# A change to a kernel

A Trainium2 kernel in raw Bass. Each change is traced through the code before it is run; then its result is given, and at the end why.

## The inputs

From the reference program:

~~~python
D_MODEL = 1024
BATCH = 1
SEQ = 2048
DEPTH = 1
PLE_DIM = 256
RWKV_HEADS = 8
RWKV_HEAD_DIM = 64
RWKV_WIDTH = RWKV_HEADS * RWKV_HEAD_DIM
DECAY_LORA = 64
AAA_LORA = 64
MV_LORA = 32
GATE_LORA = 128
LNX_EPS = 64e-5
SWA_Q_HEADS = 8
SWA_KV_HEADS = 2
SWA_HEAD_DIM = 64
SWA_GROUP = SWA_Q_HEADS // SWA_KV_HEADS
SWA_WIDTH = SWA_Q_HEADS * SWA_HEAD_DIM
SWA_KV_WIDTH = SWA_KV_HEADS * SWA_HEAD_DIM
WINDOW = 128
BLOCK = 128
ATTN_SCALE = 1.0 / math.sqrt(SWA_HEAD_DIM)
REL_BUCKETS = 32
REL_MAX_DIST = 128
MIX_WIDTH = RWKV_WIDTH + SWA_WIDTH
D_FF = 4 * D_MODEL
NORM_EPS = 1e-6
RWKV_COLS = 3 * RWKV_WIDTH + DECAY_LORA + AAA_LORA + GATE_LORA
SWA_COLS = SWA_WIDTH + 2 * SWA_KV_WIDTH
IN_COLS = RWKV_COLS + SWA_COLS
kernel_name = "hymba_rwkv7_swa_sink_hybrid"
_drawn_inputs = setup_inputs
def setup_inputs(seed: int = 0) -> dict:
    key = jax.random.key(seed)
    ks = iter(jax.random.split(key, 40))
    f32 = jnp.float32
    def nrm(shape, scale):
        return jax.random.normal(next(ks), shape, f32) * scale
    def gain(shape):
        return 1.0 + nrm(shape, 0.05)
    L, Lm1 = DEPTH, DEPTH - 1
    return {
        "x": nrm((BATCH, SEQ, D_MODEL), 1.0),
        "p": nrm((DEPTH, BATCH, SEQ, PLE_DIM), 1.0),
        "norm_mix_g": gain((L, D_MODEL)),
        "w_in": nrm((L, D_MODEL, IN_COLS), D_MODEL ** -0.5),
        "mu_shift": jax.random.uniform(next(ks), (L, RWKV_COLS), f32),
        "w0": jax.random.uniform(next(ks), (L, RWKV_WIDTH), f32, -5.0, 0.0),
        "w_up": nrm((L, DECAY_LORA, RWKV_WIDTH), 0.1),
        "a0": nrm((L, RWKV_WIDTH), 0.1),
        "a_up": nrm((L, AAA_LORA, RWKV_WIDTH), 0.5 * AAA_LORA ** -0.5),
        "g_up": nrm((L, GATE_LORA, RWKV_WIDTH), GATE_LORA ** -0.5),
        "vres_down": nrm((Lm1, D_MODEL, MV_LORA), D_MODEL ** -0.5),
        "mu_vres": jax.random.uniform(next(ks), (Lm1, MV_LORA), f32),
        "v0": 1.0 + nrm((Lm1, RWKV_WIDTH), 0.1),
        "vres_up": nrm((Lm1, MV_LORA, RWKV_WIDTH), 0.5 * MV_LORA ** -0.5),
        "k_k": 0.85 + nrm((L, RWKV_WIDTH), 0.05),
        "k_a": 1.0 + nrm((L, RWKV_WIDTH), 0.05),
        "r_k": nrm((L, RWKV_HEADS, RWKV_HEAD_DIM), 0.1),
        "lnx_g": gain((L, RWKV_WIDTH)),
        "lnx_b": nrm((L, RWKV_WIDTH), 0.01),
        "sinks": nrm((L, SWA_Q_HEADS), 1.0),
        "rel_bias": nrm((REL_BUCKETS, SWA_Q_HEADS), 0.5),
        "w_out": nrm((L, MIX_WIDTH, D_MODEL), MIX_WIDTH ** -0.5),
        "norm_mlp_g": gain((L, D_MODEL)),
        "w_ff_up": nrm((L, D_MODEL, D_FF), D_MODEL ** -0.5),
        "w_ff_down": nrm((L, D_FF, D_MODEL), D_FF ** -0.5),
        "ple_proj": nrm((L, PLE_DIM, D_MODEL), PLE_DIM ** -0.5),
        "ple_norm_g": gain((L, D_MODEL)),
        "ple_gate": nrm((L, D_MODEL, D_MODEL), D_MODEL ** -0.5),
        "final_norm_g": gain((D_MODEL,)),
    }
def setup_inputs(seed=0):
    import zlib
    import numpy as np
    out = dict(_drawn_inputs(seed))
    spreads = {}
    factors = {'w_up': 3.183,
     'a0': 3.799,
     'k_k': 14.715,
     'k_a': 2.73,
     'lnx_g': 3.455,
     'lnx_b': 30.276,
     'sinks': 8.0,
     'ple_norm_g': 3.36,
     'rel_bias': 3.228}
    for name, (base, spread) in spreads.items():
        noise = np.random.default_rng([zlib.crc32(name.encode()), seed]).standard_normal(out[name].shape)
        drawn = base * np.exp(spread * noise) if base else spread * noise
        out[name] = __import__('jax').numpy.asarray(drawn.astype(out[name].dtype))
    for name, factor in factors.items():
        out[name] = (out[name] * factor).astype(out[name].dtype)
    return out
~~~

## The kernel

This version passes the check below. Parts that the changes do not touch are left out, as marked.

~~~python
from contextlib import ExitStack
import numpy as np
import concourse.bass as bass
from concourse import mybir
F32 = mybir.dt.float32
F32R = mybir.dt.float32r
ALU = mybir.AluOpType
ACT = mybir.ActivationFunctionType
AX = mybir.AxisListType
P = 128
SEQ, D, PLE, FF = 2048, 1024, 256, 4096
DK = D // P
TILES = SEQ // P
HEADS, HD = 8, 64
RW = HEADS * HD
PAIRS = RW // P
# ... lines 17 to 29 left out
SUB = 32
# ... lines 31 to 64 left out
def head_rows():
    f = np.arange(P) // HD
# ... lines 67 to 86 left out
        assert len(self.place) == len(steps)
    def mark(self, step):
        assert self.steps[self.seen % len(self.steps)] == step, (self.steps[self.seen % len(self.steps)], step)
        self.seen += 1
        return self.sem
    def done(self, n, step):
        return self.sem, n * len(self.steps) + self.place[step] + 1
each = lambda s, a, b: [f"{s}{i}_{j}" for i in range(a) for j in range(b)]
upto = lambda s, n: [f"{s}{i}" for i in range(n)]
NORM_PE = upto("turn", 4)
NORM_DVE = [f"{s}{j}" for j in range(TPB) for s in ("inv", "xn")] + upto("lo", DK)
NORM_ACT = [f"{s}{j}" for j in range(TPB) for s in ("ss", "rms")] + upto("hi", DK)
# ... lines 99 to 105 stand in the diff
           "exp0", "esink0", "exp1", "esink1", "att", "y_rms"]
# ... lines 107 to 114 stand in the diff
def per_group(step, tail):
    out = []
    for g in range(HG):
        out += step(g, "up") + (tail if g == HG - 1 else []) + step(g, "down")
    return out
FIN_PE = (each("out", 2, 4) + upto("turn", DK)
          + per_group(lambda g, s: [f"up{g}_{i}" for i in range(8)] if s == "up" else [f"down{g}_{n}_{j}" for n in range(2) for j in range(4)],
                      ["pt"])
          + each("ple", 2, 4) + upto("xt", DK) + each("gate", 2, 4))
FIN_PE.insert(FIN_PE.index("up0_0") + 1, "inv_row")
for _turned, _last in (("turn0", "out1_3"), ("xt0", "ple1_3")):
    FIN_PE.remove(_turned)
    FIN_PE.insert(FIN_PE.index(_last), _turned)
FIN_ACT = (upto("ss0_", 4) + upto("ss1_", 3) + upto("hi", 4) + ["ss1_3"] + [f"hi{k}" for k in range(4, DK)] + ["rms", "inv_row"]
           + per_group(lambda g, s: [f"{s}{g}_{i}" for i in range(8) for s in ("square", "exact")] if s == "up" else [], upto("p_hi", 2))
           + each("e_copy", 2, 4)[:-1] + ["x2_hi0", "e_copy1_3"] + [f"x2_hi{k}" for k in range(1, DK)] + [f"{s}{j}" for s in ("ess", "erms") for j in range(4)]
           + each("sig", 2, 4))
FIN_DVE = (each("out_add", 2, 4) + upto("lo", 4) + ["ss"] + [f"lo{k}" for k in range(4, DK)] + ["inv"]
           + per_group(lambda g, s: [f"{s}{g}_{i}" for i in range(8) for s in ("relu", "h_lo")] if s == "up"
                       else [f"down_add{g}_{n}_{j}" for n in range(2) for j in range(4)], upto("p_lo", 2))
           + upto("x2_lo", DK) + [f"{s}{j}" for j in range(4) for s in ("einv", "e_norm")]
           + [f"{s}{n}_{j}" for n in range(2) for j in range(4) for s in ("gmul", "x_add")])
END_ACT = upto("sum0_", 4) + ["sum1_0", "rms0"] + [f"{s}{j - (s == 'left')}" for j in range(1, 4) for s in ("sum1_", "rms", "left")] + ["left3"]
END_DVE = upto("gained", 4) + ["rest"] + [f"{s}{j}" for j in range(4) for s in ("inv", "right")]
LAST_ACT = upto("fss", 4) + upto("frms", 4)
# ... lines 140 to 164 left out
def whole_program(norm, proj, mix, fin):
    for part in (norm(0), proj(0)):
# ... lines 167 to 178 left out
def finish_layer(nc, x, p, mixT, out, params, consts, ple_g, final_g, w_out, w_up, w_down, w_ple, w_gate, first_block):
# ... lines 180 to 182 left out
    with ExitStack() as ctx:
        sb = lambda n, s, d=F32: ctx.enter_context(nc.sbuf_tensor(n, s, d))
        sem = lambda n: ctx.enter_context(nc.semaphore(n))
        ps = ctx.enter_context(nc.psum_tensor("ps", [P, 8, 512], F32))
# ... lines 187 to 200 left out
        ones = sb("ones", [P, P])
        bias, sink = sb("bias", [P, HEADS, KEYS]), sb("sink", [P, HEADS])
        lora, gup = sb("lora", [P, RW]), sb("gup", [P, RW])
# ... lines 204 to 208 left out
        work = sb("work", [P, 7, RW])
        four = lambda i: work[:, i, :].rearrange("p (f t) -> p f t", f=PAIRS)
        SW, CUM, PINV, KK, AV, KM, T1 = range(7)
# ... lines 212 to 214 left out
        logit = work[:, KK:KM, :].rearrange("p w t -> p (w t)")[:, 0:4 * KEYS].rearrange("p (h t) -> p h t", h=4)
        pt = work[:, KK:T1 + 1, :].rearrange("p w t -> p (w t)")[:, 4 * KEYS:12 * KEYS].rearrange("p (kv j t) -> p kv j t", kv=2, j=PAIRS)
# ... lines 217 to 219 left out
        beta_t, alpha_t, kappa_t, v_t = sb("beta_t", [P, RW]), sb("alpha_t", [P, RW]), sb("kappa_t", [P, RW]), sb("v_t", [P, RW])
        gate, yb, rw = sb("gate", [P, PAIRS, P]), sb("yb", [P, PAIRS, P]), sb("rw", [P, PAIRS, P])
        ends = sb("ends", [P, PAIRS, 2])
        state = sb("state", [P, 2, PAIRS, HD])
# ... lines 224 to 226 left out
        xx = work[:, SW, :].rearrange("p (o q t) -> p o q t", o=2, q=HEADS)
        avt, xt64 = work[:, CUM, :], work[:, PINV, :].rearrange("p (q t) -> p q t", q=HEADS)
        wT = four(KK)
        sa, y, ysq = work[:, AV, :], work[:, KM, :], work[:, T1, :]
# ... lines 231 to 236 left out
        tok64 = lambda c: slice(c * CH, (c + 1) * CH)
        held64 = lambda c, a: tok64(c ^ a)
        four_tiles = [(f, a, c) for f in range(PAIRS) for a, c in ((0, 0), (1, 1), (1, 0), (0, 1))]
        half64 = lambda a: slice(a * HD, (a + 1) * HD)
        sub32 = lambda i: slice(i * SUB, (i + 1) * SUB)
        M0, M1, M2, M3 = 4, 5, 6, 7
# ... lines 243 to 261 left out
        mix_pe, mix_act, mix_dve = (Marks(sem("mix_pe"), MIX_PE), Marks(sem("mix_act"), MIX_ACT),
                                              Marks(sem("mix_dve"), MIX_DVE))
# ... lines 264 to 266 left out
        h_act, h_dve = Marks(sem("h_act"), upto("hi", 4)), Marks(sem("h_dve"), upto("lo", 4))
# ... lines 268 to 291 left out
        with nc.Block() as block:
            @block.sync
            def _(sp):
# ... lines 295 to 312 left out
                def load_qkv(t):
# ... lines 314 to 318 left out
                    if t:
                        sp.wait_ge(*mix_dve.done(t - 1, "v_turn"))
                    for i in range(P // SUB):
                        m0 = 0 if t else P // SUB - i
                        cols = slice(t * P + (i + m0) * SUB, t * P + (i + SEEN) * SUB)
                        sp.dma_start(v_raw[sub32(i), :, m0 * SUB:], zT[ZT - 1, :, cols].rearrange("(b d) t -> d b t", d=SUB)).then_inc(qkv_in, 16)
# ... lines 325 to 328 left out
                def load_v(t):
                    stored_z(t)
                    for i in range(P // SUB):
                        cols = slice(PADC + t * P + i * SUB, PADC + t * P + (i + 1) * SUB)
                        sp.dma_start(kappa_t[sub32(i), :].rearrange("d (b t) -> d b t", t=SUB),
# ... lines 334 to 339 left out
                def norm(b):
# ... lines 341 to 354 left out
                        if b == BLOCKS - 1 and f == 15:
                            load_h(0)
                        yield
                        if b < BLOCKS - 1 and f in (10, 12, 14, 16):
                            yield
                    if b == 0:
                        sp.wait_ge(set_up, 7)
                        load_qkv(0)
                        load_rw(0)
                        load_v(0)
                def mix(t):
                    for step in range(MIX_STEPS):
# ... lines 367 to 373 stand in the diff
                        if step == 18:
                            sp.wait_ge(*mix_act.done(t, "att"))
                            sp.dma_start(mixT[PAIRS:, :, t * P:(t + 1) * P].rearrange("f p t -> p f t"), attT).then_inc(att_stored, 16)
                        if step == 22 and t < TILES - 1:
                            sp.wait_ge(*mix_pe.done(t, "grow1"))
                            load_v(t + 1)
                        if step == 25:
                            sp.wait_ge(*mix_dve.done(t, "rw_gate"))
                            sp.dma_start(mixT[0:PAIRS, :, t * P:(t + 1) * P].rearrange("f p t -> p f t"), rw[:, :, :]).then_inc(rw_stored, 16)
                        yield
                def fin(b):
                    at = 0
# ... lines 386 to 446 left out
                whole_program(norm, proj, mix, fin)
# ... lines 448 to 450 left out
            def _(pe):
                T = nc.tensor
# ... lines 453 to 459 left out
                def norm_round(b, r):
# ... lines 461 to 465 left out
                    for k in (2 * r, 2 * r + 1):
                        for j in range(TPB):
                            mm = T.transpose(ps[:, norm_bank(b, k), j * P:(j + 1) * P], e[:, j, k * P:(k + 1) * P], ident)
                    mm.then_inc(norm_pe.mark(f"turn{r}"), 1)
                def norm(b):
                    pe.wait_ge(ident_in, 16)
                    for j in range(TPB):
                        pe.wait_ge(*norm_dve.done(b, f"xn{j}"))
                        for k in range(DK):
                            mm = T.transpose(ps[:, norm_bank(b, k), j * P:(j + 1) * P], e[:, j, k * P:(k + 1) * P], ident)
# ... lines 476 to 478 left out
                def proj(b):
                    hi, lo = hT[b % 2]
                    for f in range(ZT):
# ... lines 482 to 486 left out
                        if b == 0 and f == 1:
                            pe.wait_ge(ext_in, 32)
                            pe.wait_ge(relb_one, 1)
                            T.matmul(ps[0:HEADS, M0, 0:EXT], relb, oneh, start=True, stop=True).then_inc(ext_ps, 1)
                        dst = ps[:, f % 2, :]
                        for k in range(DK):
# ... lines 493 to 495 left out
                            mm = T.matmul(dst, wh, hi[:, k, :], start=(k == 0), stop=False)
                            if k == 0:
                                mm.then_inc(w_used, 1)
                            T.matmul(dst, wh, lo[:, k, :], start=False, stop=False)
                            mm = T.matmul(dst, wl, hi[:, k, :], start=False, stop=(k == DK - 1))
# ... lines 501 to 507 left out
                def mix(t):
# ... lines 509 to 511 left out
                    def scores(r):
                        for j in (2 * r, 2 * r + 1):
                            for i in range(P // SUB):
                                for kv in range(2):
                                    rows = half64(kv)
                                    mm = T.matmul(ps[sub32(i), M1 + kv, (j % 2) * KEYS:(j % 2 + 1) * KEYS], qT[rows, j, sub32(i)],
                                                  kT[rows, i * SUB:i * SUB + KEYS], start=True, stop=True)
                        mm.then_inc(mix_pe.mark(f"att{r}"), 1)
                    def probs_by_values():
                        for m in range(SEEN):
                            for i in range(P // SUB):
                                for kv in range(2):
                                    mm = T.matmul(ps[half64(kv), M0 + i, 0:P], v_win[sub32(i), m, half64(kv)],
                                                  pt[sub32(i), kv, :, m * SUB:(m + 1) * SUB], start=(m == 0), stop=(m == SEEN - 1))
                        mm.then_inc(mix_pe.mark("pv"), 1)
                    def tokens_major(name, bank, src):
                        for f in range(PAIRS):
                            mm = T.transpose(ps[:, bank, f * P:(f + 1) * P], src[:, f, :], ident)
# ... lines 530 to 535 left out
                    after(mix_act, "sig_g")
                    for f in range(PAIRS):
                        T.matmul(ps[:, M3, f * P:(f + 1) * P], lora[0:HD, f * P:(f + 1) * P], zs[0:HD, 12, :], start=True, stop=True)
                        mm = T.matmul(ps[:, M0, f * P:(f + 1) * P], lora[HD:P, f * P:(f + 1) * P], zs[HD:P, 12, :], start=True, stop=True)
                    mm.then_inc(mix_pe.mark("lora"), 1)
                    for f in range(PAIRS):
                        mm = T.matmul(ps[:, M1, f * P:(f + 1) * P], gup[:, f * P:(f + 1) * P], zs[:, 13, :], start=True, stop=True)
                    mm.then_inc(mix_pe.mark("gate"), 1)
                    after(mix_act, "kk_sq")
                    for f in range(PAIRS):
                        mm = T.matmul(ps[:, M2, 2 * f:2 * f + 2], four(T1)[:, f, :], ones[:, 0:P:HD], start=True, stop=True)
                    mm.then_inc(mix_pe.mark("norm"), 1)
                    yield
                    yield
# ... lines 550 to 564 stand in the diff
                    after(mix_dve, "alpha_t")
                    after(mix_dve, "kappa_t")
                    for g in range(2):
                        for f in (2 * g, 2 * g + 1):
                            for src, at in ((four(AV), 0), (four(KM), 2 * CH)):
                                for a in range(2):
                                    for c in range(2):
                                        at_f = (f % 2) * 4 * CH + at
                                        mm = T.matmul(ps[tok64(c), M0 + 2 * g + a, at_f:at_f + 2 * CH], src[half64(a), f, tok64(c)],
                                                      pp[half64(a), :, f, tok64(c)], start=True, stop=True)
                                    if f % 2 and at:
                                        mm.then_inc(mix_pe.mark(f"score{2 * g + a}"), 1)
                    yield
                    after(mix_dve, "mask0")
# ... lines 579 to 584 stand in the diff
                                      v_t[tok64(c), h * HD:(h + 1) * HD], start=True, stop=True)
                    mm.then_inc(mix_pe.mark("av"), 1)
                    pe.wait_ge(qkv_in, 16 * (2 + P // SUB) * (t + 1))
                    scores(0)
                    yield
# ... lines 590 to 595 stand in the diff
                                mm = T.matmul(ps[sub32(i), M0, (l % 2) * 256 + q * SUB:(l % 2) * 256 + (q + 1) * SUB], ax[sub32(i), q, :],
                                              xx[sub32(i), 1, q, :], start=True, stop=True)
                        mm.then_inc(mix_pe.mark(f"mz{l}"), 1)
                        if l == 1:
                            after(mix_dve, "logit0")
                            scores(1)
                        yield
                    after(mix_dve, "inv")
                    for h in range(HEADS):
                        a, f = pair(h)
                        q = quad(f, a)
                        for c in range(2):
                            mm = T.matmul(ps[sub32(2 * c + 1), M0, q * SUB:(q + 1) * SUB], bm[sub32(2 * c), h, 0, SUB:], xx[sub32(2 * c), 0, q, :],
# ... lines 609 to 612 left out
                    for q in range(HEADS):
                        for c in range(2):
                            mm = T.matmul(ps[sub32(2 * c), M0, 256 + q * SUB:256 + (q + 1) * SUB], ax[sub32(2 * c + 1), q, :], xx[sub32(2 * c + 1), 1, q, :],
# ... lines 616 to 623 left out
                    after(mix_act, "att")
                    for h in range(HEADS):
                        a, f = pair(h)
                        for c in range(2):
                            T.matmul(ps[half64(a), M0 + c, f * CH:(f + 1) * CH], alpha_t[tok64(c), h * HD:(h + 1) * HD],
                                     xt64[tok64(c), quad(f, a), :], start=True, stop=True)
                    for h in range(HEADS):
                        a, f = pair(h)
                        for c in range(2):
                            mm = T.matmul(ps[tok64(c), M2 + a, f * HD:(f + 1) * HD], xt64[tok64(c), quad(f, a), :], avt[tok64(c), h * HD:(h + 1) * HD],
# ... lines 634 to 636 left out
                    def state_grow(c):
                        for h in range(HEADS):
                            a, f = pair(h)
                            dst = ps[half64(a), M0 + c, f * HD:(f + 1) * HD]
                            mm = T.matmul(dst, beta_t[tok64(c), h * HD:(h + 1) * HD], sa[tok64(c), h * HD:(h + 1) * HD],
# ... lines 642 to 647 left out
                    for h in range(HEADS):
                        a, f = pair(h)
                        mm = T.matmul(ps[tok64(0), M2 + a, f * HD:(f + 1) * HD], wT[half64(a), f, tok64(0)], state[half64(a), 0, f, :],
                                      start=False, stop=(f == PAIRS - 1))
                    mm.then_inc(mix_pe.mark("sa0"), 1)
                    for h in range(HEADS):
                        a, f = pair(h)
                        for c in range(2):
                            T.matmul(ps[half64(a), M0 + c, f * HD:(f + 1) * HD], kappa_t[tok64(c), h * HD:(h + 1) * HD],
                                     v_t[tok64(c), h * HD:(h + 1) * HD], start=(f == 0), stop=False)
# ... lines 658 to 661 left out
                    def into_y(f, a, c, stationary, moving, start, stop):
                        return T.matmul(ps[held64(c, a), M2 + a, (PAIRS + f) * HD:(PAIRS + f + 1) * HD], stationary, moving, start=start, stop=stop)
                    after(mix_dve, "state0")
                    for h in range(HEADS):
                        a, f = pair(h)
                        T.matmul(ps[tok64(1), M2 + a, f * HD:(f + 1) * HD], wT[half64(a), f, tok64(1)], state[half64(a), 1, f, :],
                                 start=False, stop=(f == PAIRS - 1))
                    for f in range(PAIRS):
                        for a, c in ((0, 0), (1, 1), (0, 1), (1, 0)):
                            mm = into_y(f, a, c, pp[half64(a), 1, f, tok64(c)], state[half64(a), c, f, :], f == 0, False)
# ... lines 672 to 676 left out
                    for rows_of, src in ((3, v_t), (1, sa)):
                        for f, a, c in four_tiles:
                            h = 2 * f + a
                            mm = into_y(f, a, c, bm[tok64(c), h, rows_of, :], src[tok64(c), h * HD:(h + 1) * HD], False, rows_of == 1 and f == PAIRS - 1)
# ... lines 681 to 685 left out
                    for f in range(PAIRS):
                        mm = T.transpose(ps[:, M0, f * P:(f + 1) * P], y[:, f * P:(f + 1) * P], ident)
# ... lines 688 to 690 left out
                def fin(b):
# ... lines 692 to 697 left out
                    def by_tokens(s, hi, lo, k0, j, first, final, name, opens):
                        for k in range(2):
                            ah, al = (a[:, k0 + k, j * P:(j + 1) * P] for a in (hi, lo))
                            wh, wl = (w[:, s, k * 512:(k + 1) * 512] for w in (w_hi, w_lo))
                            mm = T.matmul(ps[:, j, :], ah, wh, start=(first and k == 0), stop=False)
                            if opens and k == 0:
                                mm.then_inc(w_used, 1)
                            T.matmul(ps[:, j, :], ah, wl, start=False, stop=False)
                            mm = T.matmul(ps[:, j, :], al, wh, start=False, stop=(final and k == 1))
                        if final:
                            mm.then_inc(fin_pe.mark(name), 1)
                    def turn(name, low, k):
                        if k >= 4:
                            done(fin_dve, f"{low}{(0, 1, 2, 4)[k - 4]}")
                        for j in range(4):
                            mm = T.transpose(ps[:, turn_bank(k), j * P:(j + 1) * P], xr[:, j, k * P:(k + 1) * P], ident)
# ... lines 714 to 734 left out
                    def up_half(s, g, i, half):
                        bank = up_bank(g, i)
                        for k in range(4 * half, 4 * half + 4):
# ... lines 738 to 740 left out
                            mm = T.matmul(ps[:, bank, :], wh, act_hi[:, k, :], start=(k == 0), stop=False)
                            if k == 0:
                                mm.then_inc(w_used, 1)
                            T.matmul(ps[:, bank, :], wh, act_lo[:, k, :], start=False, stop=False)
                            mm = T.matmul(ps[:, bank, :], wl, act_hi[:, k, :], start=False, stop=(k == DK - 1))
# ... lines 746 to 761 left out
                    for g in range(HG):
                        for i in range(8):
# ... lines 764 to 774 left out
                            if g == 0 and i == 0:
                                done(fin_dve, "inv")
                                for j in range(4):
                                    mm = T.transpose(ps[:, 2, j * P:(j + 1) * P], stat[:, 1, j:j + 1].broadcast_to([P, P]), ident)
# ... lines 779 to 845 left out
            def _(act):
# ... lines 847 to 873 left out
                def norm(b):
# ... lines 875 to 883 left out
                def bias_rows(f):
                    if f == 1:
                        act.wait_ge(ext_ps, 1)
                        S.activation(ext, ps[0:HEADS, M0, 0:EXT], ACT.Copy).then_inc(ext_sb, 1)
# ... lines 888 to 926 left out
                def mix(t):
# ... lines 928 to 931 left out
                    def exps(r):
# ... lines 933 to 935 left out
                        o.then_inc(mix_act.mark(f"exp{r}"), 1)
                        S.activation(esink[:, :], gap[:, :], ACT.Exp).then_inc(mix_act.mark(f"esink{r}"), 1)
                    def copy(step, dst, src, made):
                        after(mix_pe, made)
                        S.activation(dst, src, ACT.Copy).then_inc(mix_act.mark(step), 1)
                    for step in range(MIX_STEPS):
                        if step == 0:
                            act.wait_ge(rw_in, 16 * (t + 1))
                            S.activation(zs[0:HD, 12, :], zs[0:HD, 12, :], ACT.Tanh).then_inc(mix_act.mark("tanh"), 1)
                            S.activation(zs[:, 13, :], zs[:, 13, :], ACT.Sigmoid).then_inc(mix_act.mark("sig_g"), 1)
                            after(mix_dve, "kk_raw")
                            S.activation(work[:, T1, :], work[:, KK, :], ACT.Square).then_inc(mix_act.mark("kk_sq"), 1)
                        if step == 1:
                            after(mix_pe, "lora")
                            for name, dst, bank, base in (("sw", SW, M3, "w0"), ("av", AV, M0, "a0")):
                                for f in range(PAIRS):
                                    o = S.activation(four(dst)[:, f, :], ps[:, bank, f * P:(f + 1) * P], ACT.Sigmoid, bias=col(base)[:, f:f + 1])
                                o.then_inc(mix_act.mark(name), 1)
                        if step == 3:
                            after(mix_dve, "cum")
                            S.activation(pp[:, 1, :, :], four(CUM), ACT.Exp, scale=-DECAY).then_inc(mix_act.mark("p_inc"), 1)
                            S.activation(four(PINV), four(CUM), ACT.Exp, scale=DECAY).then_inc(mix_act.mark("p_inv"), 1)
# ... lines 958 to 960 left out
                            S.activation(pp[:, 0, :, :], four(SW), ACT.Exp, scale=-DECAY).then_inc(mix_act.mark("p_exc"), 1)
                            if t:
                                act.wait_ge(*mix_dve.done(t - 1, "rw_gate"))
# ... lines 964 to 966 left out
                        if step == 8:
# ... lines 968 to 972 left out
                            o.then_inc(mix_act.mark("avt"), 1)
# ... lines 974 to 978 left out
                        if step == 22:
                            after(mix_dve, "y_var")
                            S.activation(yvar[:, :], yvar[:, :], ACT.Sqrt, scale=1.0 / HD, bias=lnx_eps[:, 0:1]).then_inc(mix_act.mark("y_rms"), 1)
# ... lines 982 to 1119 left out
                mix_consts = ((ones[:, :], hrows), (sink[:, :], sinks.broadcast_to([P, HEADS])),
                              (lora[0:HD, :], w_lora), (lora[HD:P, :], a_lora), (gup[:, :], g_lora),
# ... lines 1122 to 1124 left out
                whole_program(norm, proj, mix, fin)
# ... lines 1126 to 1135 left out
            def _(dve):
# ... lines 1137 to 1142 left out
                def norm_scale(b, j):
# ... lines 1144 to 1146 left out
                    V.tensor_scalar(e[:, j, :], xr[:, j, :], stat[:, 0, j:j + 1], None, ALU.mult).then_inc(norm_dve.mark(f"xn{j}"), 1)
                def norm_low(b, r):
                    for k in (2 * r, 2 * r + 1):
                        dve.wait_ge(*norm_act.done(b, f"hi{k}"))
                        V.scalar_tensor_tensor(hT[b % 2][1][:, k, :], ps[:, norm_bank(b, k), :], gain_of[0][:, k:k + 1],
                                               hT[b % 2][0][:, k, :].bitcast(F32), ALU.mult, ALU.subtract).then_inc(norm_dve.mark(f"lo{k}"), 1)
                def split_mix(b, c):
                    dve.wait_ge(*h_act.done(b, f"hi{c}"))
                    part = slice(2 * c, 2 * c + 2)
                    V.tensor_tensor(h_lo[:, part, :], h_lo[:, part, :].bitcast(F32), h_hi[:, part, :].bitcast(F32),
                                    ALU.subtract).then_inc(h_dve.mark(f"lo{c}"), 1)
                def norm(b):
# ... lines 1159 to 1164 left out
                    V.tensor_scalar(omka[:, :], col("k_a"), -1.0, 1.0, ALU.mult, ALU.add).then_inc(set_up, 1)
                    yield
                def proj(b):
                    for f in range(ZT):
# ... lines 1169 to 1172 left out
                        if f < RWT:
# ... lines 1174 to 1187 left out
                            V.scalar_tensor_tensor(tmp[:, f % 2, :], tmp[:, f % 2, :], col("mu")[:, f:f + 1], now, ALU.mult, ALU.add).then_inc(
# ... lines 1189 to 1197 left out
                def mix(t):
# ... lines 1199 to 1206 left out
                    def logits(n):
                        after(mix_pe, f"att{n}")
                        for kv in range(2):
                            hs = slice(4 * kv + 2 * n, 4 * kv + 2 * n + 2)
                            o = V.scalar_tensor_tensor(logit[:, 2 * kv:2 * kv + 2, :].rearrange("p h t -> p (h t)"), ps[:, M1 + kv, 0:2 * KEYS], HD ** -0.5,
                                                       bias[:, hs, :].rearrange("p h t -> p (h t)"), ALU.mult, ALU.add)
# ... lines 1213 to 1226 left out
                        V.tensor_scalar(neg[:, :], top[:, :], -1.0, None, ALU.mult).then_inc(mix_dve.mark(f"neg{n}"), 1)
                        V.tensor_tensor(two(gap), of_round, two(top), ALU.subtract).then_inc(mix_dve.mark(f"gap{n}"), 1)
                    def probabilities(n):
                        after(mix_act, f"esink{n}")
# ... lines 1231 to 1234 left out
                        V.tensor_tensor(logit, logit, over(den[:, :], KEYS), ALU.mult).then_inc(mix_dve.mark(f"probs{n}"), 1)
                        own(f"probs{n}")
                        V.transpose(pt[:, :, 2 * n:2 * n + 2, :].rearrange("p kv j t -> p kv (j t)"), logit.rearrange("p (kv j) t -> p kv (j t)", kv=2)).then_inc(mix_dve.mark(f"pt{n}"), 1)
                    def chunk_of_sa(c):
                        after(mix_pe, f"sa{c}")
                        key = knorm[tok64(c), :].rearrange("p (f a) -> p a f", a=2).unsqueeze(3).broadcast_to([CH, 2, PAIRS, HD])
                        V.tensor_tensor(sa[tok64(c), :].rearrange("p (f a v) -> p a f v", a=2, v=HD),
                                        ps[tok64(c), M2:M2 + 2, 0:PAIRS * HD].rearrange("p a (f v) -> p a f v", f=PAIRS), key,
                                        ALU.mult).then_inc(mix_dve.mark(f"sa{c}"), 1)
                    def chunk_of_state(c):
                        after(mix_pe, f"grow{c}")
                        V.tensor_tensor(grow, ps[:, M0 + c, 0:PAIRS * HD].rearrange("p (f v) -> p f v", f=PAIRS), state[:, c, :, :],
                                        ALU.add).then_inc(mix_dve.mark(f"grow{c}"), 1)
                        own(f"grow{c}")
                        V.tensor_tensor(state[:, 1 - c, :, :], grow, ends[:, :, c:c + 1].broadcast_to([P, PAIRS, HD]), ALU.mult).then_inc(
                            mix_dve.mark(f"state{c}"), 1)
                    y3 = y.rearrange("p (h v) -> p h v", h=HEADS)
                    y_ps = ps[:, M2:M2 + 2, PAIRS * HD:].rearrange("p a (f v) -> p f a v", f=PAIRS)
                    k = zs[:, 4:8, :]
                    for step in range(MIX_STEPS):
                        if step == 0:
                            dve.wait_ge(rw_in, 16 * (t + 1))
                            V.tensor_tensor(four(KK), k, over(col("k_k"), P), ALU.mult).then_inc(mix_dve.mark("kk_raw"), 1)
                        if step == 2:
                            after(mix_act, "sw")
                            for f in range(PAIRS):
                                o = V.tensor_tensor_scan(four(CUM)[:, f, :], cst("chunk_start"), four(SW)[:, f, :], 0.0, ALU.mult, ALU.add)
                            o.then_inc(mix_dve.mark("cum"), 1)
                            after(mix_act, "av")
                            for f in range(PAIRS):
                                o = V.tensor_scalar(four(KM)[:, f, :], four(AV)[:, f, :], col("k_a")[:, f:f + 1], omka[:, f:f + 1], ALU.mult, ALU.add)
                            o.then_inc(mix_dve.mark("ascale"), 1)
                            after(mix_pe, "norm")
                            V.tensor_scalar(knorm[:, :], ps[:, M2, 0:HEADS], 1e-24, None, ALU.max).then_inc(mix_dve.mark("kk_max"), 1)
                            own("kk_max")
                            V.reciprocal(knorm[:, :], knorm[:, :]).then_inc(mix_dve.mark("kk_inv"), 1)
                        if step == 3:
                            own("cum")
                            V.tensor_tensor(four(SW), four(CUM), four(SW), ALU.subtract).then_inc(mix_dve.mark("cumx"), 1)
                            own("ascale")
                            V.tensor_tensor(four(KM), k, four(KM), ALU.mult).then_inc(mix_dve.mark("kmod"), 1)
                            own("kk_raw")
                            V.tensor_tensor(four(AV), four(KK), four(AV), ALU.mult).then_inc(mix_dve.mark("kka"), 1)
# ... lines 1278 to 1280 left out
                            V.transpose(v_t[:, :], kappa_t[:, :]).then_inc(mix_dve.mark("v_t"), 1)
                        if step == 4:
                            after(mix_act, "p_exc")
                            V.scalar_tensor_tensor(pp[:, 0, :, :], four(KK), -1.0, pp[:, 0, :, :], ALU.mult, ALU.mult).then_inc(mix_dve.mark("alpha"), 1)
                            after(mix_dve, "kka")
                            V.tensor_tensor(four(AV), four(AV), four(PINV), ALU.mult).then_inc(mix_dve.mark("beta"), 1)
                            own("alpha")
                            for f in range(PAIRS):
                                o = V.scalar_tensor_tensor(four(KK)[:, f, :], four(KM)[:, f, :], col("r_k")[:, f:f + 1], r[:, f, :], ALU.mult, ALU.mult)
                            o.then_inc(mix_dve.mark("rk"), 1)
                            own("rk")
                            V.tensor_tensor(four(KM), four(KM), four(PINV), ALU.mult).then_inc(mix_dve.mark("kappa"), 1)
                        if step == 5:
                            V.tensor_copy(ends[:, :, :], pp[:, 1, :, :].rearrange("p f (c t) -> p f c t", c=2)[:, :, :, CH - 1]).then_inc(
                                mix_dve.mark("ends"), 1)
# ... lines 1296 to 1305 stand in the diff
                            own("v_t")
                            V.tensor_copy(kappa_t[:, :], ps[:, M3, :]).then_inc(mix_dve.mark("kappa_t"), 1)
                        if step == 7:
                            for n in range(4):
                                after(mix_pe, f"score{n}")
                                h0 = 4 * (n // 2) + n % 2
                                V.tensor_tensor(bm[:, h0:h0 + 3:2, :, :].rearrange("p h a t -> p h (a t)"),
                                                ps[:, M0 + n, :].rearrange("p (h x) -> p h x", h=2),
                                                cst("score_mask").unsqueeze(1).broadcast_to([P, 2, 4 * CH]), ALU.mult).then_inc(mix_dve.mark(f"mask{n}"), 1)
                        if step == 8:
                            own("mask3")
                            own("kk_inv")
                            for i in range(4):
                                at = (i % 2) * SUB
                                o = V.tensor_tensor(xx[sub32(i), 1, :, :].rearrange("p (a f) t -> p f a t", a=2),
                                                    bm[sub32(i), :, 0, at:at + SUB].rearrange("p (f a) t -> p f a t", a=2),
                                                    over(knorm[sub32(i), :], SUB).rearrange("p (f a) t -> p f a t", a=2), ALU.mult)
                            o.then_inc(mix_dve.mark("init"), 1)
                        if 8 <= step < 8 + LEVELS:
                            l = step - 8
                            if l:
                                after(mix_pe, f"mz{l - 1}")
                                V.tensor_tensor(xx[:, 1, :, :], ps[:, M0, ((l - 1) % 2) * 256:((l - 1) % 2) * 256 + 256].rearrange("p (q t) -> p q t", q=HEADS), xx[:, 1, :, :],
                                                ALU.add).then_inc(mix_dve.mark(f"z{l}"), 1)
                            own(f"z{l}" if l else "init")
                            V.tensor_tensor(xx[:, 0, :, :], xx[:, 1, :, :],
                                            cst("level_mask")[:, l * SUB:(l + 1) * SUB].unsqueeze(1).broadcast_to([P, HEADS, SUB]),
                                            ALU.mult).then_inc(mix_dve.mark(f"up{l}"), 1)
                            own(f"up{l}")
                            V.transpose(ax.rearrange("p q t -> p (q t)"), xx[:, 0, :, :].rearrange("p q t -> p (q t)")).then_inc(mix_dve.mark(f"m{l}"), 1)
                        if step == 8:
# ... lines 1337 to 1342 stand in the diff
                                dve.wait_ge(*mix_pe.done(t - 1, "pv"))
                            V.transpose(v_win[:, :, :].rearrange("p m (b d) -> p m b d", d=SUB), v_raw[:, :, :].rearrange("p b (m t) -> p m b t", t=SUB)).then_inc(
                                mix_dve.mark("v_turn"), 1)
                        if step == 10:
                            probabilities(0)
                        if step == 11:
                            own("pt0")
                            logits(1)
                        if step == 8 + LEVELS:
                            after(mix_pe, f"mz{LEVELS - 1}")
                            V.tensor_tensor(xx[:, 1, :, :], ps[:, M0, 0:256].rearrange("p (q t) -> p q t", q=HEADS), xx[:, 1, :, :],
                                            ALU.add).then_inc(mix_dve.mark(f"z{LEVELS}"), 1)
# ... lines 1355 to 1361 left out
                            V.tensor_tensor(xt64.rearrange("p q (h t) -> p q h t", h=2), xx[:, 1, :, :].unsqueeze(2).broadcast_to([P, HEADS, 2, SUB]),
                                            cst("half_sel").rearrange("p (h t) -> p h t", h=2).unsqueeze(1).broadcast_to([P, HEADS, 2, SUB]),
                                            ALU.mult).then_inc(mix_dve.mark("xt64"), 1)
                        if step == 14:
                            after(mix_pe, "q")
                            for c in range(2):
                                rows = sub32(2 * c + 1)
                                o = V.tensor_copy(ax[rows, :, :], ps[rows, M0, 0:256].rearrange("p (q t) -> p q t", q=HEADS))
# ... lines 1370 to 1372 left out
                        if step == 15:
                            after(mix_pe, "b")
                            own("xt64")
                            for c in range(2):
                                rows = sub32(2 * c)
                                o = V.tensor_copy(xt64[rows, :, SUB:], ps[rows, M0, 256:512].rearrange("p (q t) -> p q t", q=HEADS))
                            o.then_inc(mix_dve.mark("b"), 1)
                        if step == 17:
                            after(mix_pe, "uw")
                            V.tensor_copy(wT.rearrange("p f (c t) -> p c f t", c=2),
                                          ps[:, M0:M0 + 2, 0:256].rearrange("p c (f t) -> p c f t", f=PAIRS)).then_inc(mix_dve.mark("wT"), 1)
# ... lines 1384 to 1389 left out
                        if step == 21:
# ... lines 1391 to 1393 left out
                            V.tensor_scalar(ysum[:, :], ysum[:, :], 1.0 / HD, None, ALU.mult).then_inc(mix_dve.mark("y_mean"), 1)
                            own("y_mean")
                            of_head = lambda rows, a: (ps[rows, M2 + a, PAIRS * HD:].rearrange("p (f v) -> p f v", f=PAIRS),
                                                       over(ysum[rows, :].rearrange("p (f a) -> p a f", a=2)[:, a], HD))
                            y_head = y.rearrange("p (f a v) -> p a f v", a=2, v=HD)
                            V.tensor_tensor(y_head[:, 0], *of_head(slice(0, P), 0), ALU.subtract)
# ... lines 1400 to 1403 left out
                            V.tensor_tensor(ysq, y, y, ALU.mult).then_inc(mix_dve.mark("y_sq"), 1)
# ... lines 1405 to 1408 left out
                        if step == 23:
                            after(mix_act, "y_rms")
                            V.reciprocal(yvar[:, :], yvar[:, :]).then_inc(mix_dve.mark("y_inv"), 1)
                            own("y_inv")
                            V.tensor_tensor(y3, y3, over(yvar[:, :], HD), ALU.mult).then_inc(mix_dve.mark("y_norm"), 1)
                        if step == 24:
                            after(mix_pe, "out")
                            dve.wait_ge(rw_stored, 16 * t) if t else None
                            for f in range(PAIRS):
                                o = V.tensor_scalar(rw[:, f, :], ps[:, M0, f * P:(f + 1) * P], ln[:, 0, f:f + 1], ln[:, 1, f:f + 1], ALU.mult, ALU.add)
                            o.then_inc(mix_dve.mark("rw"), 1)
                            own("rw")
                            V.tensor_tensor(rw[:, :, :], rw[:, :, :], yb[:, :, :], ALU.add).then_inc(mix_dve.mark("rw_yb"), 1)
                            own("rw_yb")
                            after(mix_act, "gate")
                            V.tensor_tensor(rw[:, :, :], rw[:, :, :], gate[:, :, :], ALU.mult).then_inc(mix_dve.mark("rw_gate"), 1)
                        yield
                def fin(b):
                    done = lambda marks, step: dve.wait_ge(*marks.done(b, step))
                    half = lambda n: slice(n * 512, (n + 1) * 512)
# ... lines 1429 to 1447 left out
                    for r in range(4):
# ... lines 1449 to 1451 left out
                        for k in (2 * r, 2 * r + 1):
                            done(fin_act, f"hi{k}")
                            V.scalar_tensor_tensor(act_lo[:, k, :], ps[:, turn_bank(k), :], gain_of[1][:, k:k + 1], act_hi[:, k, :].bitcast(F32),
                                                   ALU.mult, ALU.subtract).then_inc(fin_dve.mark(f"lo{k}"), 1)
# ... lines 1456 to 1458 left out
                    for g in range(HG):
                        for i in range(8):
# ... lines 1461 to 1465 left out
                            V.scalar_tensor_tensor(tmp[:, i % 2, :], ps[:, up_bank(g, i), :], 0.0, inv_row, ALU.max, ALU.mult).then_inc(
# ... lines 1467 to 1497 left out
                    for i in range(8):
                        chunk()
                        yield
                        if i == 1:
                            dve.wait_ge(gain_in, 16 * (2 * b + 1))
                            for j in range(4):
# ... lines 1504 to 1506 left out
                                V.scalar_tensor_tensor(e[:, j, :], e[:, j, :], stat[:, 2, j:j + 1], gain, ALU.mult, ALU.mult).then_inc(
# ... lines 1508 to 1511 left out
                        if b == BLOCKS - 1 and i == 5:
                            dve.wait_ge(gain_in, 16 * (2 * b + 2))
                            for j in range(4):
                                done(fin_dve, f"x_add0_{j}")
                                V.tensor_tensor(xr[:, j, 0:512], e[:, j, 0:512], gain[:, 0:512], ALU.mult).then_inc(end_dve.mark(f"gained{j}"), 1)
                        if b == BLOCKS - 1 and i == 6:
                            dve.wait_ge(*end_act.done(0, "sum0_3"))
                            V.tensor_scalar(stat[:, 5, :], stat[:, 3, :], 1.0 / D, NORM_EPS, ALU.mult, ALU.add).then_inc(end_dve.mark("rest"), 1)
                        if i % 4 == 3:
                            n = i // 4
                            for j in range(4):
                                done(fin_act, f"sig{n}_{j}")
                                done(fin_dve, f"e_norm{j}")
                                V.tensor_tensor(e[:, j, half(n)], tmp[:, j % 2, :], e[:, j, half(n)], ALU.mult).then_inc(fin_dve.mark(f"gmul{n}_{j}"), 1)
# ... lines 1526 to 1528 left out
                def last_scale(b, j):
# ... lines 1530 to 1533 left out
                    V.scalar_tensor_tensor(e[:, j, :], e[:, j, :], stat[:, 3, j:j + 1], gain, ALU.mult, ALU.mult).then_inc(
# ... lines 1535 to 1543 left out
                for j in range(TPB):
# ... lines 1545 to 1547 left out
                    V.scalar_tensor_tensor(e[:, j, 512:], e[:, j, 512:], stat[:, 3, j:j + 1], gain[:, 512:], ALU.mult, ALU.mult).then_inc(
                        end_dve.mark(f"right{j}"), 1)
def pack(inputs):
# ... lines 1551 to 1554 left out
    rows = np.concatenate([np.arange(RW), RW + q])
# ... lines 1556 to 1599 left out
~~~

## The check

Each version is built for the chip and then run in the instruction-level simulator with its race detector on. The run must end, and the outputs must be finite and agree with the reference within bounds. A version can fail by a data race, a semaphore race, a deadlock, NaN or inf, wrong values, a read of memory that it has not written, or a refusal by the build. The simulator fills memory that was never written with NaN and refuses most reads of bytes that still belong to an earlier tile.

## Change 1, to the kernel above

~~~diff
--- before.py
+++ after.py
@@ -99,7 +99,7 @@
 PROJ_PE = upto("z", ZT)
 PROJ_ACT = upto("copy", ZT)
 PROJ_DVE = [f"{s}{f}" for f in range(RWT) for s in ("first", "diff", "zs", "keep")]
-MIX_PE = (["lora", "gate", "norm", "bonus", "beta", "alpha", "kappa"] + upto("score", 4) + ["av", "att0", "mz0", "mz1", "att1",
+MIX_PE = (["lora", "gate", "norm", "beta", "alpha", "kappa"] + upto("score", 4) + ["bonus", "av", "att0", "mz0", "mz1", "att1",
            "mz2", "mz3", "mz4", "q", "b", "pv", "uw",
            "sa0", "grow0", "sa1", "grow1", "y", "out"])
 MIX_ACT = ["tanh", "sig_g", "kk_sq", "sw", "av", "p_inc", "p_inv", "p_exc", "gate", "beta_t", "avt",
@@ -107,8 +107,8 @@
 logits_of = lambda n: [f"{s}{n}" for s in ("logit", "max", "top", "neg", "gap")]
 probs_of = lambda n: [f"{s}{n}" for s in ("den", "inv", "probs", "pt")]
 level_of = lambda l: [f"{s}{l}" for s in ("z", "up", "m")]
-MIX_DVE = (["kk_raw", "cum", "ascale", "kk_max", "kk_inv", "cumx", "kmod", "kka", "v_t", "alpha", "beta", "rk", "kappa", "ends", "rho", "yb", "alpha_t", "kappa_t"]
-           + upto("mask", 4) + ["init", "up0", "m0", "corner"] + logits_of(0) + level_of(1) + ["v_turn"] + level_of(2) + probs_of(0) + level_of(3) + logits_of(1)
+MIX_DVE = (["kk_raw", "cum", "ascale", "kk_max", "kk_inv", "cumx", "kmod", "kka", "v_t", "alpha", "beta", "rk", "kappa", "ends", "rho", "alpha_t", "kappa_t"]
+           + upto("mask", 4) + ["init", "up0", "m0", "corner"] + logits_of(0) + ["yb"] + level_of(1) + ["v_turn"] + level_of(2) + probs_of(0) + level_of(3) + logits_of(1)
            + level_of(4) + [f"z{LEVELS}", "inv_t", "inv", "xt64", "q"] + probs_of(1)
            + ["b", "wT", "sa0", "grow0", "state0", "sa1", "y_sum", "y_mean", "y", "y_sq", "grow1", "state1", "y_var", "y_inv", "y_norm", "rw", "rw_yb", "rw_gate"])
 MIX_STEPS = 26
@@ -367,7 +367,7 @@
                         if step == 13 and t < TILES - 1:
                             sp.wait_ge(*mix_pe.done(t, "att1"))
                             load_qkv(t + 1)
-                        if step == 8 and t < TILES - 1:
+                        if step == 9 and t < TILES - 1:
                             sp.wait_ge(*mix_pe.done(t, "gate"))
                             sp.wait_ge(*mix_dve.done(t, "yb"))
                             load_rw(t + 1)
@@ -550,15 +550,13 @@
                     yield
                     yield
                     after(mix_act, "gate")
-                    after(mix_dve, "rk")
-                    T.matmul(ps[:, M0, :], ones[:, :], work[:, KK, :], start=True, stop=True).then_inc(mix_pe.mark("bonus"), 1)
+                    after(mix_dve, "beta")
                     tokens_major("beta", M1, four(AV))
                     tokens_major("alpha", M2, pp[:, 0, :, :])
                     after(mix_dve, "kappa")
                     tokens_major("kappa", M3, four(KM))
                     yield
                     yield
-                    after(mix_dve, "yb")
                     after(mix_dve, "rho")
                     after(mix_dve, "v_t")
                     after(mix_act, "beta_t")
@@ -579,6 +577,11 @@
                     after(mix_dve, "mask1")
                     after(mix_dve, "mask2")
                     after(mix_dve, "mask3")
+                    for n in range(2):
+                        for a in range(2):
+                            mm = T.matmul(ps[half64(a ^ n), M3 if n else M0, PAIRS * HD:], ones[half64(a), half64(a)],
+                                          work[half64(a), KK, n * PAIRS * HD:(n + 1) * PAIRS * HD], start=True, stop=True)
+                    mm.then_inc(mix_pe.mark("bonus"), 1)
                     for f, a, c in four_tiles:
                         h = 2 * f + a
                         mm = T.matmul(ps[held64(c, a), M3 if a else M0, f * HD:(f + 1) * HD], bm[tok64(c), h, 2, :],
@@ -590,6 +593,8 @@
                     for l in range(LEVELS):
                         if l == 0:
                             after(mix_act, "avt")
+                        if l == 1:
+                            after(mix_dve, "yb")
                         after(mix_dve, f"m{l}")
                         for q in range(HEADS):
                             for i in range(4):
@@ -1296,10 +1301,6 @@
                             own("ends")
                             V.tensor_tensor(pp[:, 1, :, :], r, pp[:, 1, :, :], ALU.mult).then_inc(mix_dve.mark("rho"), 1)
                         if step == 6:
-                            after(mix_pe, "bonus")
-                            if t:
-                                dve.wait_ge(*mix_dve.done(t - 1, "rw_gate"))
-                            V.tensor_tensor(yb[:, :, :], ps[:, M0, :].rearrange("p (f t) -> p f t", f=PAIRS), v, ALU.mult).then_inc(mix_dve.mark("yb"), 1)
                             after(mix_pe, "alpha")
                             V.tensor_copy(alpha_t[:, :], ps[:, M2, :]).then_inc(mix_dve.mark("alpha_t"), 1)
                             after(mix_pe, "kappa")
@@ -1337,6 +1338,14 @@
                             own("init")
                             V.tensor_tensor(bm[:, :, 0, SUB:], bm[:, :, 0, SUB:], over(knorm[:, :], SUB), ALU.mult).then_inc(mix_dve.mark("corner"), 1)
                             logits(0)
+                            after(mix_pe, "bonus")
+                            if t:
+                                dve.wait_ge(*mix_dve.done(t - 1, "rw_gate"))
+                            bonus = lambda rows, n: ps[rows, M3 if n else M0, PAIRS * HD:].rearrange("p (f t) -> p f t", t=P)
+                            V.tensor_tensor(yb[:, 0:2, :], bonus(slice(0, P), 0), v[:, 0:2, :], ALU.mult)
+                            for a in range(2):
+                                o = V.tensor_tensor(yb[half64(a), 2:4, :], bonus(half64(1 - a), 1), v[half64(a), 2:4, :], ALU.mult)
+                            o.then_inc(mix_dve.mark("yb"), 1)
                         if step == 9:
                             dve.wait_ge(qkv_in, 16 * (2 + P // SUB) * (t + 1))
                             if t:
~~~

### Trace

1. The hunks in order.
- `MIX_PE`: "bonus" moves from after "norm" to between "score3" and "av".
- `MIX_DVE`: "yb" moves from after "rho" to after `logits_of(0)`.
- SP: `load_rw(t + 1)` moves from step 8 to step 9; its waits on "gate" and "yb" stay.
- PE step 5: the wait on "rk" becomes a wait on "beta"; the whole-bank bonus matmul into M0 goes.
- PE step 7: `after(mix_dve, "yb")` goes.
- PE step 8: four new matmuls, [64 x 256] each, into columns 256:512 of M0 (bank 4) and M3 (bank 7), reading `ones` and `work[:, KK, :]`.
- PE level loop: `after(mix_dve, "yb")` at `l == 1`.
- DVE step 6: the old "yb" block goes, with its waits on "bonus" and on "rw_gate" of tile t-1.
- DVE step 8: both waits and three `tensor_tensor` into `yb`, reading M0, M3 and `v`.

2. Do the marks still match the lists? PE now emits lora, gate, norm, beta, alpha, kappa, score0 to score3, bonus, av, att0, as `MIX_PE` lists. DVE emits rho, alpha_t, kappa_t, mask0 to mask3, init, up0, m0, corner, the five logits marks, yb, then z1. `MIX_DVE` gives the same. The list lengths are unchanged, so `done` values only shift in place and the assert in `mark` holds.

3. Does the removed "rk" wait leave a read uncovered? `tokens_major("beta", M1, four(AV))` needs "beta", now waited on directly. `tokens_major("alpha", ...)` needs "alpha", marked before "beta" on the same semaphore, so the count covers it. The new bonus matmuls read KK, written at "rk"; PE has passed `after(mix_dve, "kappa")` and "mask3", both later counts.

4. Does the removed "yb" wait at step 6 leave M0 unguarded for the score matmuls? The last user of M0 before them is now the ACT read at "av", of the lora result. The scores follow `after(mix_act, "beta_t")`, and "av" stands before "beta_t" in `MIX_ACT`. That wait orders them.

5. Tile positions of the four matmuls, with PAIRS * HD = 256.
- n=0, a=0: rows 0:64 into M0, partitions 0:64; moving columns 0:256.
- n=0, a=1: rows 64:128 into M0, partitions 64:128.
- n=1, a=0: rows 0:64 into M3, partitions 64:128; moving columns 256:512.
- n=1, a=1: rows 64:128 into M3, partitions 0:64.
The av matmuls that follow write `ps[held64(c, a), M3 if a else M0, ...]` from row tile `tok64(c)`: for a=0 row tile c goes to M0 half c, for a=1 row tile c goes to M3 half c^1. The bonus mapping is the same, so within each bank every quadrant pair has one row tile. The Trainium skill, "PSUM — Partial Sum Buffer", reports the collision for different row tiles in one bank and quadrant; here the quadrants are disjoint. The same page states that a first matmul clears bits, not data, so the `start=True` of the av matmuls in columns 0:256 leaves the bonus in 256:512 readable. The earlier DVE reads of M0 and M3 are mask0 and mask3, both waited on just above.

6. Values and operands. `ones` is loaded from `hrows`; the fill of `head_rows` is left out, but with `f = arange(P) // HD` and the old full-matrix use, the diagonal 64 x 64 blocks give the per-head sum. n=0 holds pairs 0 and 1 in place; n=1 holds pairs 2 and 3 with halves swapped. `bonus(half64(1 - a), 1)` undoes the swap: head a went to `half64(a ^ 1)`. Each `tensor_tensor` has one PSUM input and one SBUF input, shapes [128, 2, 128] and [64, 2, 128]. The three write disjoint parts of `yb`, and the mark sits on the last. `v` appears to be a view of `zs` (its definition is left out); SP reloads only after "yb".

7. Does `logits(0)` overwrite KK before the bonus matmuls read it? `logit` starts at `work[:, KK:KM, :]`. `logits(0)` opens with `after(mix_pe, "att0")`, and "att0" is a later PE count than "bonus". The write comes after the read.

8. Bank M0 between DVE "yb" and PE "mz0". In `mz{l}` the output is `ps[sub32(i), M0, (l % 2) * 256 + q * SUB : ...]`. At l=0 this is columns 0:256 of M0, all four quadrants (i = 0 to 3). Its waits are `after(mix_act, "avt")` and `after(mix_dve, "m0")`; the wait on "yb" comes only `if l == 1`. On DVE the order is m0, corner, logit0, max0, top0, neg0, gap0, yb. The first "yb" instruction reads `ps[0:128, M0, 256:512]` after waiting on "att0", "bonus" and the previous "rw_gate". DVE first waits on "mz0" at step 9, in `after(mix_pe, f"mz{l - 1}")`, after "yb". So PE does not wait for the read, and the read does not wait for the 32 matmuls of mz0. On tile 0 both are released by earlier events and can run together; every later tile up to 15 repeats it. The wait at l=1 protects the bytes 256:512, which mz1 overwrites, but not the bank. The Trainium skill, "PSUM — Partial Sum Buffer", states that two engines on one bank and quadrant collide even at disjoint columns, and that guarding goes by bank and quadrant, not by address. A TensorE write and a VectorE read of M0 are unordered here.

9. Banks M0 and M3 between DVE "yb" and PE "av", then ACT "avt". The av matmuls write columns 0:256 of M0 and M3 after "bonus"; DVE has waited on "att0" in `logits(0)`, which covers "av". ACT at step 8 marks "avt"; its body is left out, though `after(mix_act, "avt")` before mz0 shows that it frees M0. In `MIX_ACT`, "exp0" follows "avt", and the printed DVE lines before "yb" wait on no ACT mark past "p_exc"; part of `logits` is left out. A second conflict, an ACT read against a DVE read on M0 and M3, is possible. In the earlier version DVE did not touch these banks between mask3 and z1.

10. Deadlock? "yb" needs "bonus", which needs mask3, earlier on DVE. mz1 needs "yb" and "m1"; "m1" needs mz0, which needs m0 and avt. SP at step 9 waits on "yb", which depends on nothing SP issues later; `qkv_in` for tile t was issued in tile t-1. No cycle forms. The "rw_gate" wait still precedes the write of `yb`. No SBUF or PSUM space is added.

11. Weighing. Marks, values and KK ordering close. The fault of step 8 rests on printed lines and is a missing order on every schedule, from tile 0 on; step 9 is a possible second one of the same kind. The bytes are disjoint, so a pass would need the detector to judge by address only, while the check names a PSUM bank conflict as a race. The forecast is a data race on bank M0 in the first tile.

Verdict before the run: it fails with a data race (chance of passing: 14 in 100).

### Result

The version failed with a data race.

~~~text
PsumBankConflict: PSUM bank conflict (core 0): DVE READ(ps) and the earlier Activation READ(ps) both use PSUM bank 4, partitions 0-31, and nothing orders them: the earlier instruction is Activation instruction #134 and engine DVE is only synchronized with Activation instructions through #133.
Prior Instruction I-21486 : ACT Activation wait:S[mix_pe]>=12 out=[dt.float32@work_set+512:[[3584, 128], [128, 4], [1, 64]]] in=[dt.float32@ps_set+2048:[[4096, 128], [1, 256]], 0, 1, 0] func=ActivationFunctionType.Copy 
Current Instruction I-24913 : DVE TensorTensor wait:S[mix_pe]>=11 out=[dt.float32@yb_set:[[512, 128], [1, 256]]] in=[dt.float32@ps_set+2304:[[4096, 128], [1, 256]], dt.float32@zs_set+1024:[[1792, 128], [1, 256]]] op=AluOpType.mult 
~~~

## Trying a fix

Step 9 named this pair: Activation instruction #134, the "avt" copy waiting on "av" (count 12), and the DVE "yb" read waiting on "bonus" (11), both in bank 4. DVE must wait on "avt". Step 8's mz0 write also needs "yb", so that wait moves to `l == 0`.

~~~diff
--- before.py
+++ after.py
@@ -594,5 +594,5 @@
                         if l == 0:
                             after(mix_act, "avt")
-                        if l == 1:
+                        if l == 0:
                             after(mix_dve, "yb")
                         after(mix_dve, f"m{l}")
@@ -1340,4 +1340,5 @@
                             logits(0)
                             after(mix_pe, "bonus")
+                            after(mix_act, "avt")
                             if t:
                                 dve.wait_ge(*mix_dve.done(t - 1, "rw_gate"))
~~~

The order on M0 becomes av, avt, yb, mz0, and M3 is likewise read by ACT before DVE. No mark or count changes. "avt" likely needs only "av"; "yb" needs "att0", which PE marks before mz0, so no cycle appears. The remaining risk is a left-out ACT wait or a hidden value error in the swapped bonus halves; both look unlikely. Chance of passing: 88 in 100.

The patched version passed the check.

The run confirms that the two waits clear the reported conflict and that no other fault follows in the simulator; the patched version was not run on a chip. Both orders are real, so the fault is cured. The "l == 0" hunk was not tested alone. Given up is overlap: mz0 now waits through "corner" and `logits(0)`. A wait on "yb" ahead of the ACT "avt" copies would likely also order both pairs; their lines are left out.

## Why change 1 failed

The deciding rule stands in the message and in the Trainium skill, "PSUM — Partial Sum Buffer": two engines on one bank and quadrant need an order, even for two reads at disjoint columns. Before the change DVE read the bonus at step 6, ahead of the scores, and its next printed M0 read after "av" was z1, behind mz0, which waited on "avt". By that page a chip raises a collision error, and colliding readers mostly get wrong data when the reads overlap.

The trace in hindsight. The verdict was right, but the outcome was reached by a different pair. Step 11 rested on step 8, mz0 against "yb" on M0; the message reports the pair of step 9, ACT against "yb", which was ranked only as possible because the "avt" body is left out. Step 8's gap stands in the code but was not run separately; the patched version closes it, since mz0 waits on "yb".

Step 11 is false in "the check names a PSUM bank conflict as a race": the check lists a data race and names no bank conflict, though the run reports one. Step 10's "`qkv_in` for tile t was issued in tile t-1" is false for tile 0, whose `load_qkv(0)` is issued in `proj`; the conclusion of that step holds. Step 6 guessed that `v` is a view of `zs`; the message confirms it with the input `zs_set+1024`.

To carry over. When a PSUM read moves to another step or shares a bank with another result, list every engine that touches that bank and quadrant in the new window, readers included, and find an order, by one wait or a chain of waits, between each pair of accesses from different engines. Disjoint columns do not stand in for that order.
